# A change to a kernel

A Trainium2 kernel in raw Bass. Each change is traced through the code before it is run; then its result is given, and at the end why.

## The inputs

From the reference program:

~~~python
D_MODEL = 1024
BATCH = 1
SEQ = 512
DEPTH = 1
DEC_BATCH = 8
DEC_SEQ = 4
PAST_LEN = 2048
PAGE_SIZE = 128
D_MIX = D_MODEL
NSA_WIDTH = D_MIX // 2
GM_WIDTH = D_MIX - NSA_WIDTH
HEAD_DIM = 64
N_HEADS = NSA_WIDTH // HEAD_DIM
N_KV = 2
HPG = N_HEADS // N_KV
KV_WIDTH = N_KV * HEAD_DIM
L_BLK = 64
N_SEL = 16
WINDOW = 512
WIN_QBLK = 128
SEL_QBLK = 16
CMP_HIDDEN = 2 * HEAD_DIM
GM_DIM = 64
GM_GROUPS = GM_WIDTH // GM_DIM
CHUNK = 128
N_EGROUPS = 4
EXPERTS_PER_GROUP = 4
N_EXPERTS = N_EGROUPS * EXPERTS_PER_GROUP
TOP_K = 2
EXPERT_HIDDEN = 512
N_PROJ = NSA_WIDTH + 6 * KV_WIDTH + 3 * N_HEADS + 2 * GM_WIDTH
EPS = 1e-6
NEG_INF = -1e30
kernel_name = 'hymba_gmlp_nsa_hmoe_step'
~~~

The reference program's inputs, by name, type and shape:

~~~text
x_prompt: float32 [1, 512, 1024]
x_sample: float32 [8, 4, 1024]
cache_cmp_kv: float32 [1, 160, 128, 2, 2, 64]
cache_sel_kv: float32 [1, 160, 128, 2, 2, 64]
state_win_kv: float32 [1, 8, 512, 2, 2, 64]
page_table: int32 [8, 16]
norm1_g: float32 [1, 1024]
w_in: float32 [1, 1024, 2328]
pe_cmp: float32 [1, 2, 64, 64]
w_cmp1: float32 [1, 2, 4096, 128]
w_cmp2: float32 [1, 2, 128, 64]
gm_ln_g: float32 [1, 8, 64]
gm_ln_b: float32 [1, 8, 64]
w_spatial: float32 [1, 8, 128, 128]
b_spatial: float32 [1, 8, 128]
out_norm_g: float32 [1, 1024]
w_out: float32 [1, 1024, 1024]
norm2_g: float32 [1, 1024]
w_router_group: float32 [1, 1024, 4]
b_router_group: float32 [1, 4]
w_router_expert: float32 [1, 1024, 16]
b_router_expert: float32 [1, 16]
w_gate_e: float32 [1, 16, 1024, 512]
w_up_e: float32 [1, 16, 1024, 512]
w_down_e: float32 [1, 16, 512, 1024]
final_norm_g: float32 [1024]
~~~

## The kernel

This version passes the check below. Parts that the changes do not touch are left out, as marked.

~~~python
from contextlib import ExitStack
import numpy as np
import concourse.bass as bass
from concourse import mybir
F32 = mybir.dt.float32
I32 = mybir.dt.int32
U32 = mybir.dt.uint32
ALU = mybir.AluOpType
ACT = mybir.ActivationFunctionType
AX = mybir.AxisListType.X
P = 128
D = 1024
KD = D // P
SEQ = 512
NB, NT = 8, 4
NS = NB * NT
TOK = SEQ + NS
PT = SEQ // P
TILES = PT + 1
ROWS = [P] * PT + [NS]
# ... lines 21 to 28 left out
W = 512
GM = 8
# ... lines 31 to 60 left out
CURW = NS
# ... lines 62 to 75 left out
C_QF = C_WS + NS
# ... lines 77 to 85 left out
def constants():
# ... lines 87 to 96 left out
    for hf in range(2):
        token = (hf * HALF + b) * NT + t
        for r in range(P):
            c[token[r], C_SG + hf * P + r] = 1
            c[r, C_SO + (hf * H + head[r]) * NS + token[r]] = 1
# ... lines 102 to 113 left out
    q = np.arange(NS)
    c[:NS, C_WS:C_WS + NS] = (q[:, None] // NT == q // NT) & (q[:, None] <= q)
# ... lines 116 to 125 left out
    c[:, C_CU:C_CU + NS] = np.where(mine & (back >= 0), slope[:, None] * back, BIG)
# ... lines 127 to 134 left out
    earlier = (i[None, :] < i[:, None]).astype(np.float32).reshape(1, -1)
    return c, alibi, np.repeat(earlier, P, 0)
def hybrid_layer(nc, t, o):
    scratch_h2 = nc.dram_tensor("h2_rows", (TOK, D), F32, kind="Internal").ap()
    scratch_x3 = nc.dram_tensor("x3_rows", (TOK + CAP, D), F32, kind="Internal").ap()
    with ExitStack() as ctx:
# ... lines 141 to 143 left out
        def sem(name):
            if name not in sems:
                sems[name] = ctx.enter_context(nc.semaphore(name))
            return sems[name]
# ... lines 148 to 162 left out
        vcp = sb("vcp", [P, W])
# ... lines 164 to 187 left out
        ps = ctx.enter_context(nc.psum_tensor("ps", [P, 8, 512], F32))
        pb = [ps[:, i, :] for i in range(8)]
# ... lines 190 to 194 left out
        vn = vnr[:, :].rearrange("p (i n) -> p i n", i=TILES)
        ov = vn
# ... lines 197 to 208 left out
        wst = tabs[:, 1024:2048].rearrange("p (g n) -> p g n", g=GM)
        lsq = tabs[:, 2048:2560]
        wss = tabs[0:NS, 2560:2816].rearrange("p (g n) -> p g n", g=GM)
        bst = tabs[:, 2816:2824]
        bss = tabs[0:NS, 2824:2832]
# ... lines 214 to 276 left out
        caps = vcp[:, 0:E]
# ... lines 278 to 286 left out
        SUMMED = [[SPREAD.index((i, n)) + 1 for n in range(2)] for i in range(TILES)]
        SUM_BANK = (0, 2, 4, 6, 0)
        NORM_ORDER = (0, 1, 2, 4, 3)
        NORMED = [NORM_ORDER.index(i) for i in range(TILES)]
# ... lines 291 to 294 left out
        four_units = x2[:, PT, 768:768 + NS]
# ... lines 296 to 320 left out
        def expert_units(b, first, eng, last, ahead=None):
            def unit(e, half, par):
                return e, b * E + e, par, b * (E // 2) + half
            def turn(*u):
                if ahead is not None:
                    ahead(*unit(*u))
            turn(0, 0, 0)
            first(*unit(0, 0, 0))
            turn(1, 0, 1)
            first(*unit(1, 0, 1))
            turn(2, 1, 0)
            last(*unit(0, 0, 0))
            first(*unit(2, 1, 0))
            turn(3, 1, 1)
            last(*unit(1, 0, 1))
            with eng.Fori(1, E // 2 - 1) as m:
                first(*unit(2 * m + 1, m, 1))
                turn(2 * m + 2, m + 1, 0)
                last(*unit(2 * m, m, 0))
                first(*unit(2 * m + 2, m + 1, 0))
                turn(2 * m + 3, m + 1, 1)
                last(*unit(2 * m + 1, m, 1))
            last(*unit(E - 2, E // 2 - 1, 0))
            first(*unit(E - 1, E // 2 - 1, 1))
            last(*unit(E - 1, E // 2 - 1, 1))
        def rows_of(g):
            return slice(64 * g, 64 * g + 64)
        def page_numbers(eng, first):
            return [eng.value_load(pages[0:1, first + j:first + j + 1], min_val=0, max_val=NPOOL - 1) for j in range(PAGES)]
        def load_pages(eng, numbers, table, dst, name, part=slice(0, 256)):
            for j, page in enumerate(numbers):
                eng.dma_start(dst[:, 256 * j + part.start:256 * j + part.stop],
                              table[bass.ds(page, 1), :, part].rearrange("o p n -> (o p) n")).then_inc(sem(name), 16)
        KEYS, VALUES = slice(0, 128), slice(128, 256)
# ... lines 355 to 360 stand in the diff
        LAST = len(groups) - 1
        AFTER_SCORES = {5: [("turned", 0, 0)], 6: [("turned", 0, 2)], 19: [("turned", 1, 0)], 20: [("turned", 1, 2)]}
        AFTER_ALL = {0: [("selected", 0, 0)], 1: [("selected", 0, 1)], 2: [("selected", 0, 2)], 3: [("selected", 0, 3)],
                     5: [("turned", 0, 1)], 6: [("turned", 0, 3)], 7: [("values", 0, 0)],
# ... lines 365 to 370 stand in the diff
            return 2 * i + br_ if hs[-1] == HPG - 1 else None
        ORDER = (0, 1, 2, PT, 3)
        block = ctx.enter_context(nc.Block())
        @block.sync
        def _(sp):
            def load(dst, src, name):
                sp.dma_start(dst, src).then_inc(sem(name), 16)
            def w_in(nb):
                a, b = CUT[nb]
                dst = ring[:, WIN_SLOT[nb], WIN_AT[nb]:WIN_AT[nb] + KD * (b - a)].rearrange("p (k n) -> p k n", k=KD)
                load(dst, t["w_in"][:, a:b].rearrange("(k p) n -> p k n", p=P), "ring_in%d" % WIN_SLOT[nb])
            cmp_dst = ring[:, 2:4, :].rearrange("p s n -> p (s n)")
            load(vec[:, 0:KD], t["g1"], "g1_in")
            a, b = CUT[BLK_Q]
            wv = ring[:, WIN_SLOT[BLK_Q], 0:KD * (b - a)].rearrange("p (k n) -> p k n", k=KD)
            for h in range(0, KD, KD // 2):
                load(xr[:, h * TOK:(h + KD // 2) * TOK], t["xT"][:, h * TOK:(h + KD // 2) * TOK], "x_in%d" % (h > 0))
                load(wv[:, h:h + KD // 2, :], t["w_in"][h * P:(h + KD // 2) * P, a:b].rearrange("(k p) n -> p k n", p=P), "wv_in%d" % (h > 0))
            load(pages[:, :], t["pages"], "pages_in")
            load(cst[:, :], t["consts"], "cst_in")
            load(vec[:, KD:2 * KD], t["gout"], "pe_in")
            load(pe[:, :, :], t["pe"], "pe_in")
            load(w2[:, :, :], t["w2"], "pe_in")
            load(g2w, t["g2"].to_broadcast([32, D]), "pe_in")
            load(ring[:, 0:2, :], t["w1"], "pe_in")
            sp.wait_ge(sem("pages_in"), 16)
            load_pages(sp, page_numbers(sp, 0), t["cmp_pages"], cmp_dst, "cmp_in_sp")
# ... lines 398 to 401 left out
            load(tabs[0:NS, 2560:2816], t["ws_s"], "gm_in")
# ... lines 403 to 471 left out
            def up_in_turn(e, n):
# ... lines 473 to 479 left out
                after(sp, "u_mm", {2: 0, 3: 0, 4: 1}.get(n, n - 2))
# ... lines 481 to 497 left out
            sp.wait_ge(sem("mix_used"), ORDER.index(PT) + 1)
# ... lines 499 to 557 left out
            load(gf_quarters, t["gf"].rearrange("o (q n) -> q o n", q=4).to_broadcast([4, NS, 256]), "vectors_in")
# ... lines 559 to 567 left out
        def _(te):
            def mm(out, lhsT, rhs, start=True, stop=True):
                return nc.tensor.matmul(out, lhsT, rhs, start=start, stop=stop)
# ... lines 571 to 579 left out
            def compress(s, between=None):
# ... lines 581 to 593 left out
                for c in range(2):
                    for l in range(32):
                        if between is not None and c == 0 and l == 10:
# ... lines 597 to 613 left out
            def project(n):
                nb, i = divmod(n, TILES)
                a, b = CUT[nb]
                if i == 0 and nb != BLK_Q:
                    te.wait_ge(sem("ring_in%d" % WIN_SLOT[nb]), WIN_LOADS[nb])
                if n >= 4:
                    te.wait_ge(sem("proj_out"), n - 3)
                bank = bank_of(n)
                wv = ring[:, WIN_SLOT[nb], WIN_AT[nb]:WIN_AT[nb] + KD * (b - a)].rearrange("p (k n) -> p k n", k=KD)
                if i == PT:
                    cols = (b - a) // 4
                    for k in range(KD):
                        for j in range(4):
                            ins = mm(bank[NS * j:NS * j + NS, 0:cols], xT[:, k, SEQ:TOK],
                                     wv[:, k, cols * j:cols * j + cols], k == 0, k == KD - 1)
                    ins.then_inc(sem("proj_done"), 1)
                    return
                for k in range(KD):
                    if n == 0:
                        te.wait_ge(sem("xg_ready"), k + 1)
                        te.wait_ge(sem("wv_in%d" % (k >= KD // 2)), 16)
                    ins = mm(bank[:, 0:b - a], xT[:, k, i * P:i * P + P], wv[:, k, :], k == 0, k == KD - 1)
                ins.then_inc(sem("proj_done"), 1)
            def turned(n):
# ... lines 638 to 640 left out
                te.wait_ge(sem("proj_out"), n + 1)
# ... lines 642 to 653 left out
            def small_scores(hf):
                te.wait_ge(sem("qbd_ready"), 1)
                te.wait_ge(sem("comp_ready"), 2)
                te.wait_ge(sem("proj_out"), 4 * TILES)
# ... lines 658 to 727 left out
            def sampled(piece, hf, m):
                if piece == "small":
                    small_scores(hf)
                elif piece == "window":
                    window_scores(hf)
                elif piece == "importance":
                    importance(hf)
                elif piece == "window_turned":
                    window_turned(hf)
                elif piece == "selected":
                    selected_scores(hf, m)
                elif piece == "turned":
                    selected_turned(hf, m)
                else:
                    sampled_values(hf)
            def compressed_scores(c):
                if c == 0:
                    te.wait_ge(sem("pcomp_ready"), 3)
                else:
                    te.wait_ge(sem("pct_out"), 1)
                for k in range(2):
                    at = (2 * c + k) * P
                    out = pb[7][:, 64 * k:64 * k + 64].rearrange("p (g h n) -> p h g n", g=G, h=HPG)
                    for h in range(HPG):
                        ins = mm(out[:, h], qT[:, h, at:at + P], kcp[:, :])
                ins.then_inc(sem("pcs_mm"), 1)
            def compressed_turned(c):
                te.wait_ge(sem("pcp_ready"), c + 1)
# ... lines 756 to 762 stand in the diff
                ins.then_inc(sem("pcv_mm"), 1)
            def scores(s):
# ... lines 765 to 771 stand in the diff
                for h in hs:
                    for g in range(G):
                        at = (h - hs[0]) * n
                        ins = mm(pb[g][:, at:at + n], qT[rows_of(g), h, i * P:i * P + P], kt[rows_of(g), 0:n])
                ins.then_inc(sem("score_mm"), 1)
            def turn_probs(s):
                i, b, hs = groups[s]
# ... lines 779 to 785 stand in the diff
                for g in range(G):
                    for k in range(len(hs)):
                        for m in range(i + 1):
                            at = P * (m * len(hs) + k)
                            ins = nc.tensor.transpose(pb[4 + g][:, at:at + P],
                                                      prob[s % 3][:, g, n * k + P * m:n * k + P * m + P], ident)
                    ins.then_inc(sem("pt_mm"), 1)
            def values(s):
                i, b, hs = groups[s]
                for g in range(G):
                    te.wait_ge(sem("pt_out%d" % g), s + 1)
                pair = 2 * i + b
                if hs[0] == 0:
                    te.wait_ge(sem("pcv_ready"), 4)
                    if pair >= 1:
                        te.wait_ge(sem("oT_ready"), pair)
                n = P * len(hs)
                for m in range(i + 1):
                    for g in range(G):
                        col = 128 + 256 * b + 64 * g
                        ins = mm(pb[6][rows_of(g), P * hs[0]:P * hs[0] + n], kvn[:, m, col:col + 64],
                                 pts[s % 2][:, g, n * m:n * m + n], m == 0, m == i)
                ins.then_inc(sem("pv_mm"), 1)
            def turn_results(pair):
                te.wait_ge(sem("oT_ready"), pair + 1)
                if pair >= 1:
                    te.wait_ge(sem("combined"), pair)
# ... lines 813 to 815 left out
            project(0)
            project(1)
# ... lines 818 to 820 left out
            for j in range(4):
                ins = mm(pb[6][NS * j:NS * j + NS, PT:TILES], sq[0][:, SEQ:TOK], small[:, 0:1])
            ins.then_inc(sem("rs_mm"), 1)
            te.wait_ge(sem("cst_in"), 16)
            for n in range(2, TILES):
                project(n)
# ... lines 827 to 830 left out
            for n in range(TILES, 2 * TILES):
                project(n)
                if n == TILES + 1:
                    position_bias()
                if n > TILES:
                    turned(n - 1)
            compress(1, 2 * TILES - 1)
            for n in range(2 * TILES, 3 * TILES):
                project(n)
                if n > 2 * TILES:
                    turned(n - 1)
            compress(2, 3 * TILES - 1)
            for n in range(3 * TILES, 4 * TILES):
                project(n)
            compress(3)
            project(4 * TILES)
            compress_last()
            te.wait_ge(sem("turn_out"), 3 * TILES)
            te.wait_ge(sem("pcomp_ready"), 1)
            for g in range(G):
                mm(pb[4][64 * g:64 * g + 64, 0:PBLK], w2[:, 0, :], hp[:, 0, PBLK * g:PBLK * (g + 1)])
            for half in range(2):
                ins = mm(pb[4][64 * half:64 * half + 64, 64:128], hrep, w2[:, 1, :])
            ins.then_inc(sem("comp_mm"), 1)
            project(4 * TILES + 1)
            small_scores(0)
            compressed_scores(0)
            window_scores(0)
            project(4 * TILES + 2)
            compressed_turned(0)
# ... lines 861 to 876 stand in the diff
            compressed_values(0)
            def mix_turn(r):
                i = ORDER[r]
                rows = ROWS[i]
                te.wait_ge(sem("mix_ready"), r + 1)
                if r == 0:
                    te.wait_ge(sem("biased"), units_before[LAST + 1])
                else:
                    te.wait_ge(sem("mixT_ready"), 8 * r)
                for k in range(KD):
                    src = (ov, ug)[k // 4][0:rows, i, P * (k % 4):P * (k % 4) + P]
                    ins = nc.tensor.transpose(pb[k // 4][:, P * (k % 4):P * (k % 4) + rows], src,
                                              ident[0:rows, 0:rows])
                ins.then_inc(sem("mix_used"), 1)
            wo = ring[:, 4:6, :].rearrange("p s n -> p (s n)").rearrange("p (k n) -> p k n", k=KD)
            def out_product(r, n):
                i = ORDER[r]
                if n == 0:
                    te.wait_ge(sem("mixT_ready"), 8 * (r + 1))
                    te.wait_ge(sem("ring_in4"), WOUT_LOADS[0])
                    after(te, "x2_ready", 2 * r if i == PT else 2 * r - 3 if r and ORDER[r - 1] == PT else 2 * r - 1)
                else:
                    after(te, "x2_ready", 2 * r)
                if i == PT:
                    for k in range(KD):
                        for q in range(4):
                            ins = mm(pb[5][NS * q:NS * q + NS, 0:256], mixT[r % 2][:, k, 0:NS],
# ... lines 904 to 959 left out
            def router_parts(r):
                rows = ROWS[ORDER[r]]
                te.wait_ge(sem("x2T_ready"), 2 * (r + 1))
                if r == 0:
                    te.wait_ge(sem("combined"), 8)
# ... lines 965 to 1001 left out
            def second_rows_here(n):
                te.wait_ge(sem("in_slot"), TILES + 1)
                mm(pb[5 - n], second_here, h2[0][:, W * n:W * n + W], False, True).then_inc(sem("slot_mm"), 1)
            def tokens_in_slots(r, first=0):
                te.wait_ge(sem("in_slot"), first + r + (3 if first or r == PT else 1))
                rows = ROWS[ORDER[r]]
                last = r == PT and not first
                for k in range(2):
                    ins = mm(pb[1][0:CAP, E * last:E * last + E], in_slot[0:rows, r, k, 0:CAP], slot_of[0:rows, r, k, 0, :],
                             k == 0 and (r == 0 or last), k == 1 and (r == PT or r == PT - 1 and not first))
                if r == PT or r == PT - 1 and not first:
                    ins.then_inc(sem("slot_mm"), 1)
            def weights_in_slots():
                for r in range(TILES):
                    rows = ROWS[ORDER[r]]
                    for k in range(2):
                        ins = mm(pb[7][0:CAP, 128:128 + E], in_slot[0:rows, r, k, 0:CAP],
                                 slot_of[0:rows, r, k, 1, :], r == 0 and k == 0, r == PT and k == 1)
                ins.then_inc(sem("slot_mm"), 1)
            for v in range(LAST + 4):
                if 0 < v <= LAST:
                    scores(v)
                for piece in AFTER_SCORES.get(v, ()):
                    sampled(*piece)
                if 0 <= v - 2 <= LAST:
                    turn_probs(v - 2)
                if v == LAST + 1:
# ... lines 1029 to 1040 stand in the diff
            for hh in range(H):
                for hf in range(2):
                    at = C_SO + (hf * H + hh) * NS
                    ins = mm(pb[3][0:NS, 64 * hh:64 * hh + 64], cst[:, at:at + NS], osm[:, hf, :], hf == 0, hf == 1)
            ins.then_inc(sem("osamp_mm"), 1)
            mix_turn(1)
            out_product(0, 1)
            mix_turn(2)
            out_product(1, 0)
            rows_in_columns(0, 0)
            rows_in_columns(0, 1)
            out_product(1, 1)
            router_parts(0)
            mix_turn(3)
            router_sum(0)
            out_product(2, 0)
            rows_in_columns(1, 0)
            rows_in_columns(1, 1)
            positions(0)
            out_product(2, 1)
            router_parts(1)
            mix_turn(4)
            router_sum(1)
            out_product(3, 0)
            rows_in_columns(2, 0)
            rows_in_columns(2, 1)
            positions(1)
# ... lines 1068 to 1096 left out
            def gate_up(e, n, par, turn, light_done=None, cap=CAP, in_turn=False):
                te.wait_ge(sem("xt_ready"), 2 * n + 2)
                if light_done is None:
# ... lines 1100 to 1325 left out
            def last_expert_spread(i, n, has_own):
                j = SUMMED[i][n] - 1
                te.wait_ge(sem("last_rows"), 2)
                if i == PT and n == 1:
                    te.wait_ge(sem("x3_summed"), 5)
                    te.wait_ge(sem("x3_sq"), SQUARED.index(PT) + 1)
# ... lines 1332 to 1337 left out
                if i == PT:
                    te.wait_ge(sem("x3_summed"), SUMMED[0][0])
                    for q in range(4):
                        ins = mm(bank[NS * q:NS * q + NS, 0:256], rows_of_last[:, SEQ:TOK],
# ... lines 1342 to 1372 left out
        def _(act):
# ... lines 1374 to 1394 left out
            def samples_projected(nb, n, bank):
# ... lines 1396 to 1400 left out
                for j in range(4):
                    r = slice(NS * j, NS * j + NS)
                    if nb >= BLK_V:
                        ins = A((vn, ug)[nb - BLK_V][0:NS, PT, P * j:P * j + P], bank[r, 0:P], ACT.Gelu_apprx_tanh,
                                scale=rtok[r, PT:TILES])
                    elif nb == BLK_Q:
                        g, h = j // 2, 2 * (j % 2)
                        ins = A(stg[0:NS, n % 2, :].rearrange("p (h g d) -> p g h d", h=HPG, g=G)[:, g, h:h + 2],
                                bank[r, 0:P].rearrange("p (h d) -> p h d", h=2), ACT.Copy, scale=rsq[r, PT:TILES])
                    elif nb == BLK_KC:
                        dst = stk[0:NS, 0, P * j:P * j + P] if j < 2 else kvn[0:NS, PT, P * (j - 2):P * (j - 1)]
                        ins = A(dst, bank[r, 0:P], ACT.Copy, scale=rtok[r, PT:TILES])
                    else:
                        keys = min(70 * j + 70, 256) - 70 * j
                        ins = A(kvn[0:NS, PT, 256 + 70 * j:256 + 70 * j + keys], bank[r, 0:keys], ACT.Copy,
                                scale=rtok[r, PT:TILES])
                        if j == 3:
                            ins = A(gates[0:NS, PT, :], bank[r, keys:70], ACT.Copy, scale=rtok[r, PT:TILES])
                ins.then_inc(sem("proj_out"), 1)
            def projected(n):
# ... lines 1421 to 1426 left out
                elif nb >= BLK_V:
                    A((vn, ug)[nb - BLK_V][0:rows, i, :], bank[0:rows, :], ACT.Gelu_apprx_tanh, scale=rtok[0:rows, i:i + 1]).then_inc(sem("proj_out"), 1)
                elif nb == BLK_Q:
# ... lines 1430 to 1435 left out
                    ins.then_inc(sem("proj_out"), 1)
                elif nb == BLK_KC:
# ... lines 1438 to 1440 left out
                    A(kvn[0:rows, i, 0:256], bank[0:rows, 256:512], ACT.Copy, scale=rtok[0:rows, i:i + 1]).then_inc(sem("proj_out"), 1)
                else:
                    A(kvn[0:rows, i, 256:512], bank[0:rows, 0:256], ACT.Copy, scale=rtok[0:rows, i:i + 1])
                    A(gates[0:rows, i, :], bank[0:rows, 256:280], ACT.Copy, scale=rtok[0:rows, i:i + 1]).then_inc(sem("proj_out"), 1)
# ... lines 1445 to 1469 left out
            def sampled(piece, hf, m):
                if piece == "small":
                    compressed_weights(hf)
                elif piece == "window":
                    window_weights(hf)
                elif piece == "importance":
                    importance(hf)
                elif piece == "window_turned":
                    window_turned(hf)
                elif piece == "selected" and m == 3:
                    selected_weights(hf)
                elif piece == "turned":
# ... lines 1482 to 1489 left out
            def exponentials(s):
# ... lines 1491 to 1493 left out
                if hs[0] == 0 and pair >= 4:
                    act.wait_ge(sem("combined"), pair - 3)
# ... lines 1496 to 1526 left out
            act.wait_ge(sem("gate_ready"), 1)
            for n in range(2 * TILES, 3 * TILES):
                projected(n)
            act.wait_ge(sem("proj_out"), 3 * TILES)
            A(gates[:, :, :], gates[:, :, :], ACT.Exp, scale=-1.0).then_inc(sem("gate_exp"), 1)
            compress(2)
            for n in range(3 * TILES, 4 * TILES):
                projected(n)
            act.wait_ge(sem("recip"), 2)
            A(lst, lst, ACT.Sqrt).then_inc(sem("rstd"), 1)
            compress(3)
            for c in range(2):
                A(hp[:, c, :].rearrange("p (g i b) -> p i g b", g=G, i=PT),
                  pb[6 + c][:, 128:144].rearrange("p (i g b) -> p i g b", g=G, i=PT), ACT.Gelu_apprx_tanh,
                  bias=peb[:, c:c + 1]).then_inc(sem("hc_ready"), 1)
            projected(4 * TILES)
            act.wait_ge(sem("comp_mm"), 2)
            for n in range(2):
                ins = nc.scalar.copy(kvn[32 + 32 * n:64 + 32 * n, PT, :], pb[7][32 * n:32 * n + 32, :])
            ins.then_inc(sem("comp_ready"), 1)
            projected(4 * TILES + 1)
            compressed_weights(0)
            compressed_exp(0)
            window_weights(0)
            projected(4 * TILES + 2)
            importance(0)
            projected(4 * TILES + 3)
# ... lines 1554 to 1562 stand in the diff
            def mix_square(i, junk):
                act.wait_ge(sem("mix_sq"), TILES + ORDER.index(i))
                A(junk, ov[0:ROWS[i], i, :], ACT.Square, accum_out=rt[0:ROWS[i], 367 + i:368 + i]).then_inc(sem("mix_sq"), 1)
            def mix_root(part, count):
                act.wait_ge(sem("recip"), count)
                A(part, part, ACT.Sqrt).then_inc(sem("rstd"), 1)
            def mixed(r):
                rows = ROWS[ORDER[r]]
                act.wait_ge(sem("mix_used"), r + 1)
                if r >= 2:
                    act.wait_ge(sem("out_mm"), 2 * (r - 1))
                for k in range(KD):
                    A(mixT[r % 2][:, k, 0:rows], pb[k // 4][:, P * (k % 4):P * (k % 4) + rows],
                      ACT.Copy, scale=vec[:, KD + k:KD + k + 1]).then_inc(sem("mixT_ready"), 1)
            def square_of(r, n):
                i = ORDER[r]
                act.wait_ge(sem("x2_ready"), 2 * r + n + 1)
                after(act, "x2_sq", 2 * r + n)
                A(work[0:ROWS[i], 2560:3072], x2[0:ROWS[i], i, W * n:W * n + W], ACT.Square,
                  accum_out=small[0:ROWS[i], 16 + 2 * i + n:17 + 2 * i + n]).then_inc(sem("x2_sq"), 1)
            def root_of(r):
                i = ORDER[r]
                act.wait_ge(sem("recip"), 5 + r)
                A(small[:, 48 + i:49 + i], small[:, 48 + i:49 + i], ACT.Sqrt).then_inc(sem("rstd"), 1)
            def normed(r):
                i = ORDER[r]
                rows = ROWS[i]
                act.wait_ge(sem("rstd"), 5 + r)
                after(act, "h2_out%d" % (r % 2), 16 * (r // 2))
                A(h2[r % 2][0:rows, :], x2[0:rows, i, :], ACT.Copy, scale=small[0:rows, 48 + i:49 + i]
                  ).then_inc(sem("h2_ready"), 1)
            def rows_cleared():
                act.wait_ge(sem("mix_used"), TILES)
                for n in range(2):
                    A(xe[n].rearrange("p (c n) -> p c n", c=KD), ident[:, None, :].to_broadcast([P, KD, P]), ACT.Copy, scale=0.0).then_inc(sem("osamp_out"), 1)
            def columns_out(r):
                rows = ROWS[ORDER[r]]
                act.wait_ge(sem("x2_turned"), 2 * r + 1)
                after(act, "logit_mm", 2 * r - 1)
                nc.scalar.copy(h2T[:, 0:4, 0:rows],
                               pb[2][:, :].rearrange("p (k n) -> p k n", k=4)[:, :, 0:rows]).then_inc(sem("x2T_ready"), 1)
            for v in range(LAST + 4):
                if v == 1:
                    compressed_out(1)
                for piece in AFTER_SCORES.get(v, ()):
                    sampled(*piece)
                if v <= LAST:
                    exponentials(v)
                if 0 <= v - 2 <= LAST:
# ... lines 1612 to 1629 stand in the diff
            mix_square(PT, work[0:NS, 2560:3072])
            mixed(1)
            act.wait_ge(sem("combined"), 8)
            mix_square(3, work[:, 2560:3072])
            mix_root(norms[:, :, 3:5], 4)
            act.wait_ge(sem("mix_sq"), 2 * TILES)
            square_of(0, 0)
            square_of(0, 1)
            root_of(0)
            act.wait_ge(sem("attn_done"), 1)
            for r in range(1, PT):
                mixed(r + 1)
                columns_out(r - 1)
                normed(r - 1)
                square_of(r, 0)
                square_of(r, 1)
                root_of(r)
            columns_out(3)
            normed(3)
            rows_cleared()
            square_of(4, 0)
            columns_out(4)
            act.wait_ge(sem("slot_mm"), 1)
            A(early_found, pb[1][0:CAP, 0:2], ACT.Copy, bias=EMPTY).then_inc(sem("osamp_out"), 1)
            square_of(4, 1)
            root_of(4)
# ... lines 1656 to 1725 left out
            def squares_and_roots():
# ... lines 1727 to 1743 left out
                def root(i):
                    act.wait_ge(sem("x3_sq"), SQUARED.index(i) + 1)
# ... lines 1746 to 1760 left out
                for q in range(4):
                    act.dma_start(o[1][:, 256 * q:256 * q + 256], pt_quarters[NS * q:NS * q + NS, :]).then_inc(sem("stored"), 16)
# ... lines 1763 to 1771 left out
        def _(dve):
# ... lines 1773 to 1848 left out
            V.tensor_tensor(wst, wst, cst[:, C_TRI:C_TRI + P][:, None, :].to_broadcast([P, GM, P]), ALU.mult
                            ).then_inc(sem("gm_ready"), 1)
            V.tensor_tensor(wss, wss, cst[0:NS, C_WS:C_WS + NS][:, None, :].to_broadcast([NS, GM, NS]), ALU.mult
                            ).then_inc(sem("gm_ready"), 1)
            link(V.memset(lst, 1.0))
            for i in range(TILES):
                rows = ROWS[i]
                dve.wait_ge(sem("proj_out"), BLK_V * TILES + i + 1)
                v = vn[0:rows, i, :].rearrange("p (g d) -> p g d", g=GM)
                mean, var = small[0:rows, 136:144], lst[0:rows, 8 * i:8 * i + 8]
                link(V.tensor_reduce(mean, v, AX, ALU.add))
                link(V.tensor_scalar(mean, mean, 1.0 / HD, None, ALU.mult))
                link(V.tensor_tensor(v, v, mean[:, :, None].to_broadcast([rows, GM, HD]), ALU.subtract))
                s2 = lsq[0:rows, :].rearrange("p (g d) -> p g d", g=GM)
                link(V.tensor_tensor(s2, v, v, ALU.mult))
                link(V.tensor_reduce(var, s2, AX, ALU.add))
            link(V.tensor_scalar(lst, lst, 1.0 / HD, EPS, ALU.mult, ALU.add))
            V.reciprocal(lst, lst).then_inc(sem("recip"), 1)
            dve.wait_ge(sem("rstd"), 2)
            for i in range(TILES):
                rows = ROWS[i]
                v = vn[0:rows, i, :].rearrange("p (g d) -> p g d", g=GM)
                r = lst[0:rows, 8 * i:8 * i + 8]
                link(V.tensor_tensor(v, v, r[:, :, None].to_broadcast([rows, GM, HD]), ALU.mult))
                link(V.tensor_tensor(vn[0:rows, i, :], vn[0:rows, i, :], lng[0:rows, :], ALU.mult))
                link(V.tensor_tensor(vn[0:rows, i, :], vn[0:rows, i, :], lnb[0:rows, :], ALU.add))
# ... lines 1875 to 1887 stand in the diff
                                                 op0=ALU.add, op1=ALU.mult)
                link(ins)
                dve.wait_ge(sem("kv_out"), 32 * TILES + 16)
                dve.sem_inc(sem("gm_done"), 1)
            mc, ms, mw = (small[:, 128 + k:129 + k] for k in range(3))
            lc, ls, lw = (small[:, 131 + k:132 + k] for k in range(3))
            m2 = small[:, 134:135]
            gr = small[:, 136:139]
            lows = small[:, 140:145]
            pc = small[:, 96:128]
            cur = small[:, 0:32]
            imp = small[:, 56:88]
            def ttr(out, a, b, acc, scale=1.0):
                return V.tensor_tensor_reduce(out, a, b, scale, 3.0e38, ALU.add, ALU.min, acc)
            def small_scores(hf):
                if hf == 0:
                    dve.wait_ge(sem("kvc_first"), 16)
                    dve.wait_ge(sem("kvc_out"), 16 * (TILES - 1))
                link(V.memset(cur, BIG))
                link(V.tensor_copy(cur[:, 16 * hf:16 * hf + 16], cst[:, C_CU:C_CU + 16]))
                dve.wait_ge(sem("samp_small"), hf + 1)
                out = pb[SMALL]
                ttr(pc, out[:, 0:32], cst[:, C_SB:C_SB + BLKS], mc).then_inc(sem("cmp_biased"), 1)
                link(ttr(pwin[:, WIN:WINW], out[:, 32:64], cur, m2))
                link(ttr(psel[:, PAST:SELW], out[:, 64:96], cur, lows[:, 4:5]))
                t24 = small[:, 32:56]
                link(V.tensor_tensor(t24, out[:, 96:120], cst[:, C_HM:C_HM + 24], ALU.mult))
# ... lines 1915 to 1962 left out
            def sampled(piece, hf, m):
                if piece == "small":
                    small_scores(hf)
                elif piece == "window":
                    window_scores(hf)
                elif piece == "importance":
                    importance(hf)
                elif piece == "selected":
                    selected_scores(hf, m)
                elif piece == "values":
# ... lines 1973 to 2018 left out
            def combine(pair):
                i, b = divmod(pair, 2)
                dve.wait_ge(sem("probs"), H * (pair + 1))
                if pair == 0:
                    dve.wait_ge(sem("pcv_ready"), 4)
                at = 376 + 8 * (pair % 4)
                ri = rt[:, 152:160]
                link(V.reciprocal(ri, rt[:, at:at + 8]))
                link(V.tensor_tensor(ri, ri, gates[:, i, 8 + 8 * b:16 + 8 * b], ALU.mult))
                dve.wait_ge(sem("o_turned"), pair + 1)
                scaled = pair_scaled
                link(V.tensor_tensor(scaled.rearrange("p (g h d) -> p g h d", g=G, h=HPG),
                                     pb[7][:, :].rearrange("p (h g d) -> p g h d", g=G, h=HPG),
                                     ri.rearrange("p (g h) -> p g h", g=G)[:, :, :, None].to_broadcast([P, G, HPG, HD]),
                                     ALU.mult))
                V.tensor_tensor(ov[:, i, :], ov[:, i, :], scaled, ALU.add).then_inc(sem("combined"), 1)
                dve.wait_ge(sem("combined"), pair + 1)
            dve.wait_ge(sem("hc_ready"), 10)
            V.tensor_copy(hrep.rearrange("p (g h n) -> p g h n", g=G, h=HPG),
                          hp[:, 1, :].rearrange("p (g n) -> p g n", g=G)[:, :, None, :].to_broadcast([P, G, HPG, PBLK])
                          ).then_inc(sem("pcomp_ready"), 1)
            dve.wait_ge(sem("comp_mm"), 2)
            V.tensor_copy(kcs[:, :], pb[6][:, 0:256]).then_inc(sem("comp_ready"), 1)
            dve.wait_ge(sem("comp_mm"), 3)
            link(V.memset(kcp[:, :], 0.0))
            for g in range(G):
                ins = V.tensor_copy(kcp[rows_of(g), PBLK * g:PBLK * g + PBLK], pb[4][rows_of(g), 0:PBLK])
            ins.then_inc(sem("pcomp_ready"), 1)
            link(V.tensor_copy(small[:, 96:160], pb[4][:, 64:128]))
            V.tensor_tensor(vcp[:, :].rearrange("p (h d) -> p h d", h=H),
                            small[:, 96:160][:, None, :].to_broadcast([P, H, HD]),
                            cst[:, C_VM:C_VM + H][:, :, None].to_broadcast([P, H, HD]), ALU.mult
                            ).then_inc(sem("pcomp_ready"), 1)
            dve.wait_ge(sem("pcomp_ready"), 3)
            small_scores(0)
            compressed_biased(0)
            window_scores(0)
            compressed_probs(0)
# ... lines 2057 to 2067 stand in the diff
            def mix_scaled(i):
                rows = ROWS[i]
                for m in range(2):
                    v = (ov, ug)[m][0:rows, i, :]
                    ins = V.tensor_scalar(v, v, norms[0:rows, 1 - m, i:i + 1], None, ALU.mult)
                    if m == 0:
                        link(ins)
                ins.then_inc(sem("mix_ready"), 1)
# ... lines 2076 to 2084 stand in the diff
                    mix_mean(norms[:, :, 0:3])
                if v == LAST:
# ... lines 2087 to 2093 stand in the diff
            dve.wait_ge(sem("mix_sq"), 2 * TILES)
            mix_mean(norms[:, :, 3:5])
            dve.wait_ge(sem("rstd"), 4)
            mix_scaled(PT)
            mix_scaled(3)
            token = rt[:, 500:500 + TILES]
            logits, gmax, turned8 = rt[:, 0:120], rt[:, 120:128], rt[:, 136:144]
            two8, best8 = rt[:, 128:136], rt[:, 180:188]
            mask4, le, turned16 = rt[:, 144:148], rt[:, 148:164], rt[:, 164:180]
            oh = rt[:, 188:268].rearrange("p (i e) -> p i e", e=E)
            run = rt[:, 268:284]
            ge, ex2 = rt[:, 284:304].rearrange("p (i e) -> p i e", e=4), rt[:, 304:309]
            w1c = rt[:, 309:314]
            wk = rt[:, 314:324].rearrange("p (i k) -> p i k", k=2)
            prod = rt[:, 324:356].rearrange("p (k e) -> p k e", k=2)
            pos = rt[:, 440:450].rearrange("p (i k) -> p i k", k=2)
            gsum = rt[:, 450:455]
            second16 = rt[:, 456:472]
            def routing_prepared():
                dve.wait_ge(sem("vectors_in"), 32)
                link(V.memset(work[:, 2240:2520], 0.0))
                V.tensor_reduce(quarter_sum, ident.rearrange("p (q c) -> p c q", q=4)[:, 0:24, :], AX, ALU.add)
                link(V.memset(brg[:, 4:8], -BIG))
                for a, b, n in ((0, 0, 4), (4, 8, E)):
                    V.tensor_tensor(wrg[:, :, b:b + n], wr[:, :, a:a + n],
                                    vec[:, 2 * KD:3 * KD][:, :, None].to_broadcast([P, KD, n]), ALU.mult)
                    ins = V.tensor_copy(brg[:, b:b + n], br[:, a:a + n])
# ... lines 2121 to 2128 left out
            def residual(r, n):
# ... lines 2130 to 2135 left out
                if i == PT:
                    for q in (2 * n, 2 * n + 1):
                        v = x2[0:NS, PT, 256 * q:256 * q + 256]
                        ins = V.tensor_tensor(v, pb[5][NS * q:NS * q + NS, 0:256], v, ALU.add)
# ... lines 2140 to 2450 left out
            def sums_and_norms():
# ... lines 2452 to 2455 left out
                link(V.tensor_copy(same_row.rearrange("p (q m) -> p q m", q=4), four_units[:, None, :].to_broadcast([P, 4, NS])))
# ... lines 2457 to 2494 left out
        def _(po):
# ... lines 2496 to 2510 left out
            for i in range(TILES):
                po.wait_ge(sem("proj_out"), BLK_KC * TILES + i + 1)
# ... lines 2513 to 2515 left out
            for i in range(TILES):
# ... lines 2517 to 2519 left out
                po.wait_ge(sem("proj_out"), BLK_KW * TILES + i + 1)
# ... lines 2521 to 2526 left out
            po.dma_start(o[8], vn[0:NS, PT, :]).then_inc(sem("kv_out"), 16)
# ... lines 2528 to 2619 left out
def _layouts(inp):
    def a(name):
        return np.asarray(inp[name])
    x = np.concatenate([a("x_prompt")[0], a("x_sample").reshape(NS, D)], 0)
    consts, alibi, earlier = constants()
# ... lines 2625 to 2629 left out
    return {
# ... lines 2631 to 2642 left out
        "ws_t": ws.transpose(2, 0, 1).reshape(P, GM * P),
        "ws_s": np.tile(ws[:, :NT, :NT].transpose(2, 0, 1), (NB, 1, NB)).reshape(NS, GM * NS),
# ... lines 2645 to 2654 left out
_OUTS = [(SEQ, D), (NS, D)] + [(SEQ, 256), (NS, 256)] * 3 + [(NS, 512)]
_SHAPES = [(1, SEQ, D), (NB, NT, D)] + [(1, 1, SEQ, 2, G, HD), (1, NB, NT, 2, G, HD)] * 3 + [(1, NB, NT, GM, HD)]
# ... lines 2657 to 2671 left out
~~~

## The check

Each version is built for the chip and then run in the instruction-level simulator with its race detector on. The run must end, and the outputs must be finite and agree with the reference within bounds. A version can fail by a data race, a semaphore race, a deadlock, NaN or inf, wrong values, a read of memory that it has not written, or a refusal by the build. The simulator fills memory that was never written with NaN and refuses most reads of bytes that still belong to an earlier tile.

## Change 1, to the kernel above

~~~diff
--- before.py
+++ after.py
@@ -355,6 +355,7 @@
         def bank_of(n):
             return pb[(0, 1, 4, 5)[n % 4] if n // TILES == BLK_U else n % 4]
         SMALL, STREAM = 3, 2
+        GATED = (2, 3, 4, 5, 6, 7, 0, 1)
         heads_at_once = (4, 2, 1, 1)
         groups = [(i, br_, range(h, h + heads_at_once[i])) for i in range(PT) for br_ in range(2)
                   for h in range(0, HPG, heads_at_once[i])]
@@ -365,6 +366,7 @@
                      8: [("small", 1, 0), ("window", 1, 0)], 10: [("importance", 1, 0)], 11: [("window_turned", 1, 0)],
                      14: [("selected", 1, 0)], 15: [("selected", 1, 1)], 16: [("selected", 1, 2)], 17: [("selected", 1, 3)],
                      19: [("turned", 1, 1)], 20: [("turned", 1, 3)], 21: [("values", 1, 0)]}
+        WEIGHED = {**AFTER_ALL, 8: [], 9: AFTER_ALL[8]}
         units_before = [sum(G * len(hs) for _, _, hs in groups[:s]) for s in range(len(groups) + 1)]
         def pair_ended(s):
             i, br_, hs = groups[s]
@@ -756,7 +758,7 @@
                 nc.tensor.transpose(pb[7][:, 128:256], xc, ident).then_inc(sem("pct_mm"), 1)
             def compressed_values(c):
                 te.wait_ge(sem("pct_out"), 2)
-                te.wait_ge(sem("gm_done"), 3)
+                te.wait_ge(sem("gm_done"), 1)
                 after(te, "pcv_ready", 2 * c)
                 for k in range(2):
                     ins = mm(pb[7 - k][:, :], pcT[c][rows_of(k), :], vcp[rows_of(k), :])
@@ -765,7 +767,7 @@
                 i, b, hs = groups[s]
                 n = P * (i + 1)
                 if s == 0:
-                    te.wait_ge(sem("gm_done"), 1)
+                    te.wait_ge(sem("gm_done"), 2)
                 else:
                     te.wait_ge(sem("biased"), units_before[s])
                 kt = (ksT, kwT)[b]
@@ -779,7 +781,7 @@
                 n = P * (i + 1)
                 te.wait_ge(sem("probs"), units_before[s + 1])
                 if s == 0:
-                    te.wait_ge(sem("gm_done"), 2)
+                    te.wait_ge(sem("gm_done"), 3)
                 else:
                     te.wait_ge(sem("pt_out0"), s)
                     te.wait_ge(sem("pt_out1"), s)
@@ -861,16 +863,17 @@
             importance(0)
             project(4 * TILES + 3)
             compressed_scores(1)
-            project(4 * TILES + 4)
-            te.wait_ge(sem("proj_out"), 5 * TILES)
             te.wait_ge(sem("gm_ready"), 3)
             te.wait_ge(sem("comp_ready"), 2)
             for g in range(GM):
+                ins = mm(pb[6][0:NS, 64 * g:64 * g + 64], wss[:, g, :], vn[0:NS, PT, 64 * g:64 * g + 64])
+            ins.then_inc(sem("gm_mm"), 1)
+            project(4 * TILES + 4)
+            for g in GATED:
+                if g % 2 == 0:
+                    te.wait_ge(sem("proj_out"), 4 * TILES + (5, 2, 3, 4)[g // 2])
                 mm(pb[(0, 1, 4, 5)[g // 2]][:, 256 * (g % 2):256 * (g % 2) + 256], wst[:, g, :], vn[:, 0:PT, 64 * g:64 * g + 64]
                    ).then_inc(sem("gm_mm"), 1)
-            for g in range(GM):
-                ins = mm(pb[6][0:NS, 64 * g:64 * g + 64], wss[:, g, :], vn[0:NS, PT, 64 * g:64 * g + 64])
-            ins.then_inc(sem("gm_mm"), 1)
             compressed_turned(1)
             window_turned(0)
             scores(0)
@@ -1029,12 +1032,12 @@
                     mix_turn(0)
                 if 0 <= v - 3 <= LAST:
                     values(v - 3)
-                if v == 0:
-                    compressed_values(1)
                 if v >= 4 and pair_ended(v - 4) is not None:
                     turn_results(pair_ended(v - 4))
                 for piece in AFTER_ALL.get(v, ()):
                     sampled(*piece)
+                if v == 0:
+                    compressed_values(1)
             out_product(0, 0)
             turn_results(7)
             te.wait_ge(sem("samp_o"), 2)
@@ -1554,9 +1557,10 @@
             projected(4 * TILES + 4)
             compressed_exp(1)
             window_turned(0)
-            act.wait_ge(sem("gm_done"), 3)
             compressed_out(0)
             def gated_square(i):
+                if i == 0:
+                    act.wait_ge(sem("gm_done"), 3)
                 after(act, "mix_sq", i)
                 A(vcp[0:ROWS[i], :], ug[0:ROWS[i], i, :], ACT.Square,
                   accum_out=rt[0:ROWS[i], 362 + i:363 + i]).then_inc(sem("mix_sq"), 1)
@@ -1612,18 +1616,18 @@
                     probs_out(v - 2)
                 if 2 <= v < 2 + TILES:
                     gated_square(v - 2)
-                if v == LAST - 2:
-                    act.wait_ge(sem("combined"), 6)
-                    for i in range(3):
-                        mix_square(i, vcp[:, :])
                 if v == LAST - 1:
                     mix_root(norms[:, :, 0:3], 3)
                 if v == LAST + 1:
                     mixed(0)
                 if v >= 3 and pair_ended(v - 3) is not None:
                     results_out(pair_ended(v - 3), v - 3)
-                for piece in AFTER_ALL.get(v, ()):
+                for piece in WEIGHED.get(v, ()):
                     sampled(*piece)
+                if v == LAST - 2:
+                    act.wait_ge(sem("combined"), 6)
+                    for i in range(3):
+                        mix_square(i, vcp[:, :])
             act.wait_ge(sem("osamp_mm"), 1)
             nc.scalar.copy(ov[0:NS, PT, :], pb[3][0:NS, :]).then_inc(sem("osamp_out"), 1)
             act.wait_ge(sem("osamp_out"), 1)
@@ -1875,13 +1879,15 @@
             dve.sem_inc(sem("gm_ready"), 1)
             def gating(groups_now):
                 for g in groups_now:
-                    dve.wait_ge(sem("gm_mm"), 2 * (g // 2) + 2)
+                    dve.wait_ge(sem("gm_mm"), 3 + GATED.index(g) // 2 * 2)
+                    dve.wait_ge(sem("proj_out"), 5 * TILES)
                     u = ug[:, 0:PT, 64 * g:64 * g + 64]
                     src = pb[(0, 1, 4, 5)[g // 2]][:, 256 * (g % 2):256 * (g % 2) + 256].rearrange("p (c d) -> p c d", c=PT)
                     ins = V.scalar_tensor_tensor(out=u, in0=src, scalar=bst[:, g:g + 1], in1=u, op0=ALU.add, op1=ALU.mult)
                 ins.then_inc(sem("gm_done"), 1)
             def gating_samples():
-                dve.wait_ge(sem("gm_mm"), GM + 1)
+                dve.wait_ge(sem("gm_mm"), 1)
+                dve.wait_ge(sem("proj_out"), 5 * TILES)
                 for g in range(GM):
                     u = ug[0:NS, PT, 64 * g:64 * g + 64]
                     ins = V.scalar_tensor_tensor(out=u, in0=pb[6][0:NS, 64 * g:64 * g + 64], scalar=bss[:, g:g + 1], in1=u,
@@ -2057,11 +2063,10 @@
             compressed_out(0)
             importance(0)
             compressed_biased(1)
+            gating_samples()
             compressed_probs(1)
-            gating(range(0, 4))
-            gating(range(4, GM))
+            gating((2, 3, 0, 1))
             compressed_out(1)
-            gating_samples()
             def mix_mean(part):
                 link(V.tensor_scalar(part, part, 1.0 / W, EPS, ALU.mult, ALU.add))
                 V.reciprocal(part, part).then_inc(sem("recip"), 1)
@@ -2076,9 +2081,13 @@
             for v in range(LAST + 6):
                 if v <= LAST:
                     bias(v)
+                if v == 0:
+                    gating((4, 5, 6, 7))
+                if v == 5:
+                    combine(0)
                 if 0 <= v - 2 <= LAST:
                     probs_out(v - 2)
-                if v >= 5 and pair_ended(v - 5) is not None:
+                if v > 5 and pair_ended(v - 5) is not None:
                     combine(pair_ended(v - 5))
                 if v == LAST - 1:
                     dve.wait_ge(sem("mix_sq"), TILES + 3)
@@ -2087,7 +2096,7 @@
                     dve.wait_ge(sem("rstd"), 3)
                     for i in range(3):
                         mix_scaled(i)
-                for piece in AFTER_ALL.get(v, ()):
+                for piece in WEIGHED.get(v, ()):
                     sampled(*piece)
             link(V.memset(small[:, 0:64], 1.0))
             dve.sem_inc(sem("attn_done"), 1)
~~~

### Trace

1. Hunks in order.
 - Adds `GATED = (2, 3, 4, 5, 6, 7, 0, 1)`.
 - Adds `WEIGHED`, which is `AFTER_ALL` with the v=8 pieces moved to v=9.
 - `compressed_values`: `gm_done` wait 3→1. `scores(0)`: 1→2. `turn_probs(0)`: 2→3.
 - TensorE: sample gating into pb[6] now precedes `project(24)`; prompt gating runs in `GATED` order with a `proj_out` wait per bank (pb 0, 1, 4, 5).
 - TensorE: `compressed_values(1)` at v=0 moves behind `selected(0,0)`.
 - ScalarE: `gm_done` 3 moves from before `compressed_out(0)` into `gated_square(0)`.
 - ScalarE: `mix_square` (vcp junk) moves to the end of v=19; pieces come from `WEIGHED`.
 - VectorE: new `gm_mm` and `proj_out` waits; `gating_samples` first, then groups 2,3,0,1, then 4..7 inside v=0 after `bias(0)`.
 - VectorE: `combine(0)` precedes `probs_out(3)` at v=5; pieces come from `WEIGHED`.

2. Projection banks. `vn, ug` indexed by `nb - BLK_V` and the final block `4 * TILES` give BLK_U = 4. `bank_of` gives n=20 pb0, 21 pb1, 22 pb4, 23 pb5, 24 pb0. Does each gating matmul wait for its bank's evacuation? `4 * TILES + (5, 2, 3, 4)[g // 2]`: g=2 uses pb1 and waits 22 (n=21 out); g=4 uses pb4, waits 23; g=6 uses pb5, waits 24; g=0 uses pb0, waits 25 (n=24 out). All four match. `project(24)` itself waits `proj_out` 21, so pb0 is free for it.

3. `gm_mm` counts. Samples give 1, then g=2,3 give 3; 4,5 give 5; 6,7 give 7; 0,1 give 9. VectorE waits `3 + GATED.index(g) // 2 * 2`: g=2 and 3 → 3, g=4 → 5, g=6 → 7, g=0 → 3+6 = 9. Both halves of a bank are written before it is read, so no TensorE write meets a VectorE read in one bank. All increments come from TensorE, whose matmuls the Trainium skill's TensorE page says complete in program order; the count is unambiguous.

4. Does gating read finished `ug`? The old TensorE wait for 25 is gone, but both VectorE functions now have `dve.wait_ge(sem("proj_out"), 5 * TILES)`. The sample row, `ug[0:NS, PT]`, comes from n=24 and is covered.

5. Is pb[6] free for the earlier sample matmuls? The printed readers are `kcs` on VectorE, and the ScalarE `hp` reads, which precede ScalarE's `comp_ready` increment. The `comp_ready` 2 wait stands before the loop, and `gm_ready` 3 covers `wss` and `vn`. The bank used by `importance` is not printed. It also runs at v=10, among 0, 1, 4, 5, 6 and 7 in constant use, which points to banks 2 and 3.

6. `gm_done` meanings: 1 = samples (pb6 read), 2 = groups 2,3,0,1 (pb1, pb0), 3 = groups 4..7 (pb4, pb5). `compressed_values` writes pb7, pb6 and waits 1, plus `pct_out` 2 for pb7. `scores(0)` writes pb0, pb1 and waits 2. `turn_probs(0)` writes pb4, pb5 and waits 3. Each wait names exactly its reader. The `sem_inc` for samples follows `link(ins)`, and the two later increments ride on VectorE instructions in order.

7. `ov = vn`: can ScalarE overwrite `vn` before gating has read it, now that `gm_done` 3 no longer precedes `compressed_out(0)`? The body is left out. Its input is made by `compressed_values(0)`, whose `pcv_mm` follows every gating matmul on TensorE in program order, so the `vn` reads are over. VectorE gating reads only PSUM, `ug` and the biases. The sample row's store has its `kv_out` wait in `gating_samples`.

8. vcp: `gated_square` uses it as junk, and TensorE `compressed_values(1)`, now later, reads it. ScalarE runs `compressed_out(1)` at v=1, which must await `pcv_mm` 2, and the first `gated_square` is at v=2. Its `ug` read has `gm_done` 3 at i=0. Order holds.

9. Deadlock near the loop's start. VectorE `gating_samples` needs `proj_out` 25. That needs ScalarE `projected(24)` and TensorE `project(24)`, behind `compressed_scores(1)`, whose `pct_out` 1 VectorE gave earlier in `compressed_out(0)`. ScalarE's `compressed_exp(1)` needs `compressed_biased(1)`, which VectorE issues before the samples. `scores(0)` needs `gm_done` 2, before VectorE's `compressed_out(1)`; `compressed_turned(1)` needs `compressed_probs(1)`, also earlier. Then `bias(0)` takes `scores(0)`, gating 4..7 needs `gm_mm` 7, and `turn_probs(0)` at v=2 gets 3. No cycle appears.

10. `selected(0,0)` can now run on TensorE before gating 4..7 has read pb4/5. Does it write there? Its bank is not printed; `STREAM` is 2, and its v=2 and v=3 pieces run among live use of 0, 1, 4–7, so bank 2 is the consistent reading. ScalarE `exponentials(0)` may also overlap gating 4..7, whose SBUF inputs are `bst` and `ug`; the `prob` allocation is left out.

11. `WEIGHED`: key 9 is absent from `AFTER_ALL`, so nothing is lost. TensorE writes small(1) and window(1) at v=8; VectorE drains at v=9 after `bias(9)`, which needs TensorE `scores(9)`. Would TensorE stall in v=8 on that drain? Only if one half needed several fills; a half is 128 rows by a 512 window, one bank. TensorE v=9 needs `biased` from `bias(8)` and `pt_out` 7 from `probs_out(6)` at v=8, so it proceeds. `importance(1)` at v=10 follows ScalarE and VectorE v=9, neither of which needs TensorE v=10.

12. `combine(0)` at v=5: `pair_ended(0)` is 0, and `v > 5` prevents a repeat. It needs `probs` 8, `pcv_ready` 4 and `o_turned` 1 from TensorE v=4. TensorE v=4 needs only `pt_out` 2, from v=3, so `probs_out(3)` is not required first.

13. `mix_square` at v=19: the groups number 2+4+8+8 = 22, LAST 21. `combined` 6 comes from pair 5, ending at s=13, combined at v=18. VectorE waits `mix_sq` 8 at v=20, after ScalarE's v=19. No loop; the `rt` columns are unchanged.

14. Weighing: no fault is found. The riskiest access is the `turn_probs(0)` write to pb4/5 against the late gating read, closed by `te.wait_ge(sem("gm_done"), 3)`. Residual risk lies in unprinted banks and aliases that the old `gm_done` 3 wait may have shielded. The forecast is a pass.

Verdict before the run: it passes the check (chance of passing: 83 in 100).

### Result

The version passed the check.

## Why change 1 passed

A near version failed with a data race:

~~~text
PsumBankConflict: PSUM bank conflict (core 0): DVE READ(ps) and the earlier PE WRITE(ps) both use PSUM bank 1, partitions 0-31, and nothing orders them: the earlier instruction is PE instruction #702 and engine DVE is only synchronized with PE instructions through #701.
Prior Instruction I-3363 :  PE Matmult out=[dt.float32@ps_set+768:[[4096, 128], [1, 256]]] in=[dt.float32@vnr_set+192:[[2560, 128], [512, 4], [1, 64]], dt.float32@tabs_set+1408:[[4096, 128], [1, 128]]] start_tensor_calc=True stop_tensor_calc=True tile_size=(128, 128) tile_position=(0, 0)  update:S[gm_mm]++1
[cut]
~~~

From that version to this one:

~~~diff
--- before.py
+++ after.py
@@ -1880,5 +1880,5 @@
             def gating(groups_now):
                 for g in groups_now:
-                    dve.wait_ge(sem("gm_mm"), 2 + GATED.index(g))
+                    dve.wait_ge(sem("gm_mm"), 3 + GATED.index(g) // 2 * 2)
                     dve.wait_ge(sem("proj_out"), 5 * TILES)
                     u = ug[:, 0:PT, 64 * g:64 * g + 64]
~~~

The easiest place to break is the handover of a PSUM bank from TensorE to VectorE. Two groups share each bank: `pb[(0, 1, 4, 5)[g // 2]][:, 256 * (g % 2):256 * (g % 2) + 256]`. For the first group of a pair, waiting only for its own matmul would leave its partner's write still open in the same bank.

The line that holds it is `dve.wait_ge(sem("gm_mm"), 3 + GATED.index(g) // 2 * 2)`. The samples raise `gm_mm` to 1, and each group adds 1 in `GATED` order. The waits are therefore 3 for groups 2 and 3, 5 for 4 and 5, 7 for 6 and 7, and 9 for 0 and 1. Both halves are complete before either is read.

The near version waited `2 + GATED.index(g)`, which is 2 for g=2: the samples plus group 2 alone. Its message fits group 3. Output offset 768 is bank 1, column 256; `vnr_set+192` is 64 * 3; `tabs_set+1408` is 1024 + 128 * 3. VectorE was ordered only through #701, and the write was #702.

The deciding rule is in the message and on the Trainium skill's PSUM page: two engines must be kept apart by bank and quadrant, not by address. The reading of group 2's columns is likely, since the message names only a DVE read in bank 1.

The trace in hindsight. The forecast was right. Step 3 decided it: "Both halves of a bank are written before it is read", with waits 3, 5, 7 and 9, which recount correctly.

Step 12 is false in "TensorE v=4 needs only `pt_out` 2". That iteration also waits for `biased` 24 in `scores(4)`, `probs` 20 in `turn_probs(2)`, `pcv_ready` 4 in `values(1)`, and `oT_ready` 1 in `values(1)` and `turn_results(0)`. None of the printed waits needs `probs_out(3)`, so its conclusion stands. Step 11's list for TensorE v=9 is short in the same way: `turn_probs(7)` also waits for `probs`, `values(6)` for `pcv_ready` 4 and `oT_ready` 4, and `turn_results(3)` for `oT_ready` 4 and `combined` 3. By the printed loops none of these needs the pieces moved to v=9.

Steps 5, 7, 8, 9, 10 and 11 rested partly on left-out bodies or inferred banks. The pass settles for the simulated run that those accesses raised no conflict and that the moved `combine(0)` and `WEIGHED` pieces do not deadlock. It does not confirm the guessed banks, and behaviour on a chip is not run.

To carry over. When a change reorders matmuls that fill one PSUM bank in parts, recount the semaphore and check that each reader on another engine waits for the last write into that bank and quadrant, not just for the part it reads, unless the later write itself waits for the reader.
